# A change to a kernel

A Trainium2 kernel in raw Bass. Each change is traced through the code before it is run; then its result is given, and at the end why.

## The inputs

From the reference program:

~~~python
D_MODEL = 1024
BATCH = 1
SEQ = 512
DEPTH = 2
GRID_W = 64
CTX_LEN = 256
D_SSM = 512
D_FNET = 512
SSM_GROUP = 16
N_SSM_GROUPS = D_SSM // SSM_GROUP
STATE = 64
N_FNET_HEADS = 4
FNET_HEAD = D_FNET // N_FNET_HEADS
D_FF = 2816
N_MOD = 9
EPS = 1e-6
DT_MIN = 1e-3
DT_MAX = 1e-1
POS_BASE = 10000.0
kernel_name = "hybrid_s5_fnet_macaron_adaln_block"
_drawn_inputs = setup_inputs
def setup_inputs(seed: int = 0) -> dict:
    key = jax.random.key(seed)
    ks = jax.random.split(key, 24)
    f32 = jnp.float32
    D = D_MODEL
    G, P, H = N_SSM_GROUPS, STATE, SSM_GROUP
    nrm = lambda k, shape, s: jax.random.normal(k, shape, f32) * s
    n_idx = jnp.arange(P, dtype=f32)
    return {
        "x": nrm(ks[0], (BATCH, SEQ, D), 1.0),
        "c": nrm(ks[1], (BATCH, D), 1.0),
        "ctx": nrm(ks[2], (BATCH, CTX_LEN, D), 1.0),
        "c_ctx": nrm(ks[3], (D,), 1.0),
        "w_ada": nrm(ks[4], (DEPTH, D, N_MOD * D), 0.5 * D ** -0.5),
        "b_ada": nrm(ks[5], (DEPTH, N_MOD * D), 0.01),
        "norm_g": 1.0 + nrm(ks[6], (DEPTH, 6, D), 0.02),
        "ffn1_gu": nrm(ks[7], (DEPTH, D, 2 * D_FF), D ** -0.5),
        "ffn1_down": nrm(ks[8], (DEPTH, D_FF, D), D_FF ** -0.5),
        "ffn2_gu": nrm(ks[9], (DEPTH, D, 2 * D_FF), D ** -0.5),
        "ffn2_down": nrm(ks[10], (DEPTH, D_FF, D), D_FF ** -0.5),
        "w_in": nrm(ks[11], (DEPTH, D, D_SSM + D_FNET), D ** -0.5),
        "w_out": nrm(ks[12], (DEPTH, D_SSM + D_FNET, D), (D_SSM + D_FNET) ** -0.5),
        "ssm_lam_re": -0.5 + nrm(ks[13], (DEPTH, 2, G, P), 0.01),
        "ssm_lam_im": math.pi * n_idx + nrm(ks[14], (DEPTH, 2, G, P), 0.01),
        "ssm_log_dt": jax.random.uniform(ks[15], (DEPTH, 2, G), f32, math.log(DT_MIN), math.log(DT_MAX)),
        "ssm_b_re": nrm(ks[16], (DEPTH, 2, G, P, H), (2 * H) ** -0.5),
        "ssm_b_im": nrm(ks[17], (DEPTH, 2, G, P, H), (2 * H) ** -0.5),
        "ssm_c_re": nrm(ks[18], (DEPTH, 2, G, H, P), 2 ** -0.5),
        "ssm_c_im": nrm(ks[19], (DEPTH, 2, G, H, P), 2 ** -0.5),
        "ssm_d": nrm(ks[20], (DEPTH, D_SSM), 1.0),
        "w_glu": nrm(ks[21], (DEPTH, D_SSM, D_SSM), D_SSM ** -0.5),
        "w_fmix": nrm(ks[22], (DEPTH, N_FNET_HEADS, FNET_HEAD, FNET_HEAD), FNET_HEAD ** -0.5),
    }
def setup_inputs(seed=0):
    import zlib
    import numpy as np
    out = dict(_drawn_inputs(seed))
    spreads = {}
    factors = {'b_ada': 3.746, 'norm_g': 4.388, 'ssm_lam_re': 8.0}
    for name, (base, spread) in spreads.items():
        noise = np.random.default_rng([zlib.crc32(name.encode()), seed]).standard_normal(out[name].shape)
        drawn = base * np.exp(spread * noise) if base else spread * noise
        out[name] = __import__('jax').numpy.asarray(drawn.astype(out[name].dtype))
    for name, factor in factors.items():
        out[name] = (out[name] * factor).astype(out[name].dtype)
    return out
~~~

## The kernel

This version passes the check below. Parts that the changes do not touch are left out, as marked.

~~~python
import math
from contextlib import ExitStack
import numpy as np
import concourse.bass as bass
from concourse import mybir
DEPTH, D, SEQ, CTX = 2, 1024, 512, 256
TOK = SEQ + CTX
FF = 2816
KC = D // 128
FC = FF // 128
NMOD = 9
EPS = 1e-6
GRID_W = 64
DS = 512
HC = DS // 128
GH = 16
NST = 64
T8 = 8
NCH = TOK // T8
CCH = CTX // T8
NPAIR = 16
LD = 2 * NPAIR
QP = NPAIR // HC
QT = 2 * QP
QG = 2 * QP
STRIP = (2 * T8 - 1) * GH
# ... lines 27 to 29 left out
RIDE = 3
# ... lines 31 to 40 left out
def build(nc, x, c, ctx_in, c_ctx, w_ada, b_ada, norm_g, ffn1_gu, ffn1_down, ffn2_gu, ffn2_down, w_in, w_out,
          lam_re, lam_im, log_dt, b_re, b_im, c_re, c_im, ssm_d, w_glu, w_fmix,
# ... lines 43 to 46 left out
    def sb(name, shape, kb, dt=f32):
        return nc.alloc_sbuf_tensor_at(name, shape, dt, offset=BASE + int(kb * K))
    def sem(name):
        return stack.enter_context(nc.semaphore(name))
# ... lines 51 to 64 left out
    modraw = keep("modraw", [128, DEPTH * NMOD * KC, 2])
    gT = keep("gT", [128, DEPTH * 6 * KC])
    adaB = keep("adaB", [128, DEPTH * NMOD * KC])
# ... lines 68 to 70 left out
    skipD = keep("skipD", [128, 2, DEPTH, HC])
# ... lines 72 to 83 left out
    mask = sb("mask", [128, GH], 207.75)
    piv_low = keep("piv_low", [128, NPIV - 2, 2, LD])
    piv_top = sb("piv_top", [128, 2, LD], 207.5)
    assert small[0] <= 122, small[0]
    midH = sb("midH", [128, 4, TOK], 122, f32r)
    midL = sb("midL", [128, 4, TOK], 134, f32r)
    yT = sb("yT", [128, KC, TOK], 146)
    adaW = sb("adaW", [128, 2, KC, RIDE * 128], 170)
    sq = sb("sq", [128, KC, TOK], 170)
    sgate = sb("sgate", [128, 2, TOK], 194)
# ... lines 94 to 105 stand in the diff
    posC = sb("posC", [128, 4, GRID_W], 125.5)
    lamT = sb("lamT", [128, 2, 128], 127)
    lt = sb("lt", [128, 20, 2 * LD], 129)
    gV = sb("gV", [128, 2, QP, 128], 0)
    gVT = sb("gVT", [128, 2, QP, 128], 0)
    gW = sb("gW", [128, 2, QP, 128], 4)
    gt = sb("gt", [128, 2, QP, 128], 8)
    CTr = sb("CTr", [128, LD, GH], 12)
    CTi = sb("CTi", [128, LD, GH], 14)
    BbR = sb("BbR", [128, LD, GH], 16)
    BbI = sb("BbI", [128, LD, GH], 18)
    Bw = sb("Bw", [128, 2, 2, QP, 2 * GH], 20)
    strip = sb("strip", [128, 2, STRIP], 22)
    brow = sb("brow", [128, 2, LD, GH], 0)
# ... lines 120 to 123 left out
    dterm = sb("dterm", [128, 2, GH], 10)
# ... lines 125 to 148 left out
    W_d = scratch("W_d", [DEPTH, HC, 128, 2 * QT * 128])
    VT_d = scratch("VT_d", [DEPTH, HC, 128, 2 * QT * 128])
    E_d = scratch("E_d", [DEPTH, HC, 128, 2 * QT * NCH])
    strip_d = scratch("strip_d", [DEPTH, HC, 16, QG * STRIP])
    u_d = scratch("u_d", [DEPTH, HC, 128, TOK])
    y_d = scratch("y_d", [DEPTH, HC, 128, QG * NCH])
# ... lines 155 to 157 left out
    w_lo = sem("w_lo")
    w_used = sem("w_used")
    dve_chain, pool_chain = sem("dve_chain"), sem("pool_chain")
    counts = {"dve": 0, "pool": 0}
    def dlink(dve, ins):
        counts["dve"] += 1
        ins.then_inc(dve_chain, 1)
    def dsync(dve):
        dve.wait_ge(dve_chain, counts["dve"])
    def plink(pool, ins):
        counts["pool"] += 1
        ins.then_inc(pool_chain, 1)
        pool.wait_ge(pool_chain, counts["pool"])
    ada_first = [sem(f"ada_first{i}") for i in range(6)]
    ada_ready = [sem("ada_ready0"), sem("ada_ready1")]
    ada_step = [sem("ada_step0"), sem("ada_step1")]
    ada_used = sem("ada_used")
    ada_sums, fold_made = sem("ada_sums"), sem("fold_made")
    ada_rows = sem("ada_rows")
    ada_turned = sem("ada_turned")
    ada_taken = sem("ada_taken")
    unit = 0
    NPH = FC // 2
    FFN_COUNTS = {"down_ready": (KC - 1) * NPH, "gate_read": FC, "up_read": FC, "down_read": KC * (NPH + 1),
                  "mid_hi": FC, "mid_lo": FC}
    GEN_COUNTS = {"rows": 16 * 4, "ct_ps": 1, "ct": 1, "v_made": PIECES,
# ... lines 184 to 219 left out
    rows = sem("rows")
# ... lines 221 to 269 left out
    made = {"ffn": 0, "mix": 0, "post": 0, "pre": 0, "gen": 0, "spill": 0}
# ... lines 271 to 278 left out
    def make_ffn(tag, layer, gu, down, tok0, ride0, gen):
        nonlocal unit
        F = Section("ffn", FFN_COUNTS)
        F.tag, F.layer, F.tok0, F.ride0, F.base = tag, layer, tok0, ride0, unit
        unit += 6 * (FC // 2)
        F.late = [unit + 1, unit + 2]
        F.gen = Section("gen", GEN_COUNTS) if gen else None
        F.spill = make_spill() if gen else None
        F.late_rides = 0 if ride0 is None else 1
        F.slots = 3 if gen else 4
        F.gu = gu[layer].rearrange("(k p) n -> p k n", p=128)
        F.down = down[layer].rearrange("(f p) n -> p f n", p=128)
# ... lines 291 to 296 left out
    def make_pre(layer, k, tok0):
        N = Section("pre", {})
# ... lines 299 to 301 left out
    def make_mixer(tag, layer, gen):
        nonlocal unit
        M = Section("mix", MIX_COUNTS)
        M.tag, M.layer, M.base = tag, layer, unit
# ... lines 306 to 309 left out
        M.tok0 = CTX if layer == DEPTH - 1 else 0
# ... lines 311 to 327 left out
    pres = [pre_first] + [p[3] for p in plan[:-1]]
    for p, pre, N in zip(plan, pres, [None] + [p[2] for p in plan]):
        p[1].pre = pre
        p[1].post = p[2]
        p[1].next = p[3]
        pre.after = N
    NU = unit
    s_par, s_dt, s_xin, s_pos, s_id = sem("s_par"), sem("s_dt"), sem("s_xin"), sem("s_pos"), sem("s_id")
# ... lines 336 to 347 left out
    def load_unit(sp, n, src):
        if n >= RAW_SLOTS:
            sp.wait_ge(w_lo, n - RAW_SLOTS + 1)
# ... lines 351 to 361 left out
    def split_lo(dve, n):
# ... lines 363 to 365 left out
        nc.vector.tensor_tensor(wL[:, n % SPLIT_SLOTS, :], raw[:, n % RAW_SLOTS, :],
                                wH[:, n % SPLIT_SLOTS, :].bitcast(f32), ALU.subtract).then_inc(w_lo, 1)
# ... lines 368 to 373 left out
        return ins
    def project(tok0, slot, wpairs, xh, xl, shift=0):
        for i, (t0, w) in enumerate(halves(tok0)):
            t0 -= shift
            ins = three([(a, b, xh[:, k, t0:t0 + w], xl[:, k, t0:t0 + w]) for k, (a, b) in enumerate(wpairs)],
                        ps[:, 2 * slot + i, 0:w], True, True)
        return ins
# ... lines 381 to 387 stand in the diff
        order += [(k, u) for u in range(count) for k in range(lead, KC)]
        for k, u in order:
            if u == 0:
                pe.wait_ge(h_lo, KC * pre.nth + k + 1)
            wh, wl = wtile(base + u)
            for i, (t0, w) in enumerate(halves(pre.tok0)):
                ins = three([(wh[:, k, :], wl[:, k, :], hH[:, k, t0:t0 + w], hL[:, k, t0:t0 + w])],
# ... lines 395 to 400 stand in the diff
            load_unit(sp, F.base + i + 1, F.gu[:, :, FF + f * 128:FF + (f + 1) * 128])
        gate_up(0, 0)
        gate_up(1, 2)
        for s in range(NPH - 1):
            gate_up(2 * s + 2, 4 + 6 * s)
            gate_up(2 * s + 3, 6 + 6 * s)
            if s == 0 and F.gen:
                gen_sync(sp, F.layer, F)
            for j in range(2):
                load_unit(sp, F.base + 8 + 6 * s + j, F.down[:, 2 * s + j, :])
        for j in range(2):
            load_unit(sp, F.base + 6 * NPH - 2 + j, F.down[:, FC - 2 + j, :])
        if F.gen:
            sp.wait_ge(e_store, F.gen.n0["e_store"] + 16 * PIECES)
            sp.dma_start(fmixW[:], w_fmix[F.layer].rearrange("n p d -> p n d")).then_inc(fmix_in, 16)
# ... lines 416 to 422 stand in the diff
    AHEAD = 4
    def ride_at(F, s, j):
        q = 2 * s + j - F.late_rides
        return F.ride0 + q if F.ride0 is not None and q >= 0 else None
    def last_ride(F, s):
        return F.ride0 + FFN_RIDES - 1 if F.ride0 is not None and F.late_rides and s == NPH - 2 else None
# ... lines 429 to 435 stand in the diff
        done = ada_step[R % 2]
        before = STEPS * ((R - FIRST_RIDES) // 2)
        w = adaW[:, R % 2]
        stt, ts_ = nc.vector.scalar_tensor_tensor, nc.vector.tensor_scalar
        for i in range(first, last):
            k, v = i // 2, 1 - i % 2
            needed = before + (i if i < 4 else i - 1)
            if needed:
                dve.wait_ge(done, needed)
            if i == 0 and R > FIRST_RIDES:
                dve.wait_ge(ada_step[(R - 1) % 2], STEPS * ((R - 1 - FIRST_RIDES) // 2) + 4)
            if i == 0:
                dve.wait_ge(ada_ready[R % 2], 16 * ((R - FIRST_RIDES) // 2 + 1))
                ins = ts_(adaP[:], w[:, 0], siluC[:, 0, 0:1], None, ALU.mult)
            elif i == 1:
# ... lines 451 to 457 left out
    def block_sums(R):
        at = 0 if R >= FIRST_RIDES + FFN_RIDES else 40 * RIDE
        return modraw[:, at:at + 8 * RIDE, :].rearrange("p a b -> p (a b)")[:, (R % 2) * 24:(R % 2) * 24 + 24]
    def fold(R):
        at = 8 * RIDE if R >= FIRST_RIDES + FFN_RIDES else 28 * RIDE
        return modraw[:, at:at + 6 * RIDE, :].rearrange("p a b -> p (a b)")[:, 0:32]
# ... lines 464 to 468 left out
                dlink(dve, ins)
                dsync(dve)
        ins.then_inc(fold_made, 1)
    def ada_block_sums(dve, R):
        n = R - FIRST_RIDES
        dve.wait_ge(ada_step[R % 2], STEPS * (n // 2 + 1))
        if n >= 2:
# ... lines 476 to 486 stand in the diff
        ins.then_inc(ada_used, 1)
    def ada_turn(pe, R, bank, col):
        pe.wait_ge(ada_rows, R + 1)
        nc.tensor.transpose(ps[:, bank, col:col + 128], modrow[:], ident[:]).then_inc(ada_turned, 1)
    def take_rows(act, R, bank, col):
        act.wait_ge(ada_used, R + 1)
        if R >= 1:
            act.wait_ge(ada_turned, R)
        else:
            act.wait_ge(s_id, 5)
        for j in range(RIDE):
            ins = nc.scalar.activation(modrow[32 * j:32 * j + 2, :], ps[32 * j:32 * j + 2, bank, col:col + 128], ACT.Copy)
        ins.then_inc(ada_rows, 1)
    def take_turned(act, R, bank, col):
        act.wait_ge(ada_turned, R + 1)
        nc.scalar.activation(modraw[:, R * RIDE:(R + 1) * RIDE, :],
                             ps[:, bank, col:col + 32 * RIDE].rearrange("p (a b) -> p a b", b=32)[:, :, 0:2], ACT.Copy)\
            .then_inc(ada_taken, 1)
    def ada_columns(pe, R, bank, col):
        pe.wait_ge(ada_sums, R - FIRST_RIDES + 1)
        pe.wait_ge(fold_made, 1 + R // (FIRST_RIDES + FFN_RIDES))
        sums = block_sums(R).rearrange("p (v j q) -> p q j v", v=2, q=4)
        for q in range(4):
            ins = nc.tensor.matmul(ps[32 * q:32 * q + 32, bank, col:col + 2 * RIDE], fold(R), sums[:, q],
                                   start=True, stop=True)
        ins.then_inc(ada_used, 1)
    def take_columns(act, R, bank, col):
        act.wait_ge(ada_used, R + 1)
        for v in range(2):
            ins = nc.scalar.activation(modraw[:, R * RIDE:(R + 1) * RIDE, v],
                                       ps[:, bank, col:col + 2 * RIDE].rearrange("p (a b) -> p b a", b=2)[:, 1 - v],
                                       ACT.Copy)
        ins.then_inc(ada_taken, 1)
    def take_columns_late(dve, R, bank, col):
        dve.wait_ge(ada_used, R + 1)
        for v in range(2):
            ins = nc.vector.tensor_copy(modraw[:, R * RIDE:(R + 1) * RIDE, v],
                                        ps[:, bank, col:col + 2 * RIDE].rearrange("p (a b) -> p b a", b=2)[:, 1 - v])
        ins.then_inc(ada_taken, 1)
    def tile_slot(F, g):
        return g % F.slots
    def wait_tile(pe, F, g):
        if g < 4:
            pair, part = 0, g
        elif (g - 4) % 12 < 4 and g < 4 + 12 * (NPH - 1):
# ... lines 532 to 541 left out
    def ffn_tensor(pe, F, pre):
        def gate_up(i, g, ride):
            if g >= F.slots:
                wait_tile(pe, F, g - F.slots)
            if ride is not None:
                ada_columns(pe, ride, 2 * tile_slot(F, g), TOK // 2)
            n = F.base + i
            pe.wait_ge(w_lo, n + 1)
            wh, wl = wtile(n)
            project(F.tok0, tile_slot(F, g), [(wh[:, k, :], wl[:, k, :]) for k in range(KC)], hH, hL).then_inc(w_used, 1)
        def down(i, g, p, between=None):
            n = F.base + i
            pe.wait_ge(w_lo, n + 2)
# ... lines 555 to 557 left out
            for m in range(KC):
# ... lines 559 to 565 left out
                if m == 3 and between:
                    between()
                if m + 1 == LAST_RIDE_CHUNK and last_ride(F, p) is not None:
# ... lines 569 to 571 left out
        def last_down():
# ... lines 573 to 580 left out
            pe.wait_ge(w_lo, n + 1)
# ... lines 582 to 585 left out
            pe.wait_ge(w_lo, n + 2)
# ... lines 587 to 592 left out
            for h, (t0, w) in enumerate(halves(F.tok0)):
                for m in (KC - 2, KC - 1):
                    if h == 0:
                        wait_tile(pe, F, g + m - F.slots)
                    ins = three([(ah[:, m, :], al[:, m, :], midH[:, s0, t0:t0 + w], midL[:, s0, t0:t0 + w]),
                                 (bh[:, m, :], bl[:, m, :], midH[:, s0 + 1, t0:t0 + w], midL[:, s0 + 1, t0:t0 + w])],
                                ps[:, 2 * tile_slot(F, g + m) + h, 0:w], True, True)
                    if h < len(halves(F.tok0)) - 1:
                        ins.then_inc(half_ps, 1)
# ... lines 602 to 609 stand in the diff
                gate_up(4 + 6 * s + i, 4 + 12 * s + i, ride)
            piece = s - 1 if F.gen and 1 <= s <= PIECES else None
            down(8 + 6 * s, 8 + 12 * s, s, None if piece is None else lambda: gen_turn(pe, F.gen, piece))
            if F.gen and s == 0:
                gen_columns(pe, F.gen)
            if piece is not None:
                gen_lags(pe, F.gen, piece)
        last_down()
    def head_weights(pe, S):
        pe.wait_ge(fmix_in, S.n0["fmix_in"] + 32)
        pe.wait_ge(strip_taken, S.n0["strip_taken"] + PIECES)
        for n in range(HC):
            for a in range(2):
                col = (n % 2) * 256 + a * 128
                ins = nc.tensor.matmul(ps[:, 6 + n // 2, col:col + 128], headDft[:, a, :], fmixW[:, n, :], start=True,
                                       stop=True)
        ins.then_inc(cw_ps, 1)
    def ffn_scalar(act, F, N):
# ... lines 628 to 634 stand in the diff
        def gate(i, g, f, ride):
            act.wait_ge(w_used, F.base + i + 1)
            if ride is not None:
                take_columns(act, ride, 2 * tile_slot(F, g), TOK // 2)
                next_ride(ride + 2)
            if f >= 2:
                act.wait_ge(up_read, F.n0["up_read"] + f - 1)
            nc.scalar.activation(sb_pair(sgate[:, f % 2, :], F.tok0), ps_pair(tile_slot(F, g), F.tok0), ACT.Silu)\
                .then_inc(gate_read, 1)
            split_hi(act, F.base + i + 3)
        def up(i, f):
            act.wait_ge(up_read, F.n0["up_read"] + f + 1)
            nc.scalar.activation(midH[:, f % 4, F.tok0:TOK], midF[:, f % 2, F.tok0:TOK], ACT.Copy).then_inc(mid_hi, 1)
# ... lines 648 to 654 stand in the diff
                gate(i, 4 + 12 * s + 2 * j, f, ride_at(F, s, j))
                up(i + 1, f)
            piece = s - 1 if F.gen and 1 <= s <= PIECES else None
            if piece is not None:
                gen_take_turned(act, F.layer, F.gen, piece)
            split_hi(act, F.base + 8 + 6 * s + 3)
            split_hi(act, F.base + 9 + 6 * s + 3)
            if F.gen and s == 0:
                gen_take_columns(act, F.gen)
            if piece is not None:
# ... lines 665 to 669 left out
    def ffn_vector(dve, F):
        if F.ride0 == FIRST_RIDES + FFN_RIDES:
            make_fold(dve, F.ride0)
# ... lines 673 to 686 left out
        def down(i, g, p, ride=None, last=None, following=None):
            for m in range(KC):
# ... lines 689 to 694 left out
                if ride is not None and EARLY + m < STEPS:
                    ada_steps(dve, ride, EARLY + m, EARLY + m + 1)
                if following is not None and m >= KC - AHEAD:
                    ada_steps(dve, following, m - (KC - AHEAD), m - (KC - AHEAD) + 1)
                if last is not None and m < 4:
# ... lines 700 to 704 left out
                if last is not None and m == LAST_RIDE_CHUNK:
# ... lines 706 to 712 left out
        for j in range(2):
            if F.ride0 is not None and F.gen:
                ada_steps(dve, F.ride0, j * KC, (j + 1) * KC)
            split_lo(dve, F.base + 2 * j + 3)
            up(2 * j + 1, 2 * j + 1, j)
            if F.ride0 is not None and not F.gen:
                ada_steps(dve, F.ride0, j * KC, (j + 1) * KC)
        for s in range(NPH - 1):
            more = F.ride0 is not None and s < NPH - 2
            if F.ride0 is not None and 2 * s + 1 > F.late_rides:
                ada_steps(dve, ride_at(F, s, 1), AHEAD, STEPS)
            for j in range(2):
# ... lines 725 to 727 left out
                elif j and last_ride(F, s) is not None:
# ... lines 729 to 754 left out
    def gen_sync(sp, l, F):
        sp.wait_ge(x_spill, 16 * F.spill)
        sp.wait_ge(h_lo, KC * F.pre.nth + KC)
        for i, (bt, ct) in enumerate(((b_re, c_re), (b_im, c_im))):
            sp.dma_start(brow[:, i], bt[l].rearrange("d (q g) p h -> (g p) (d q) h", g=2)).then_inc(rows, 16)
            sp.dma_start(crow[:, i], ct[l].rearrange("d (q g) h p -> (g h) (d q) p", g=8)).then_inc(rows, 16)
    def gen_columns(pe, S):
        pe.wait_ge(rows, S.n0["rows"] + 16 * 4)
# ... lines 763 to 788 left out
    def gen_lags(pe, S, i):
# ... lines 790 to 801 left out
        def behind(half, a, dd, p):
            return gW[half, a, p, 16:128]
        def centre(half, a, dd, p):
            return (CTr, CTi)[a][half, dd * NPAIR + q * QP + p, :]
        if d == 0:
            lag_term(T8 * GH, STRIP, 0, 0, ahead, True, False)
            ins = lag_term(T8 * GH, STRIP, 1, 0, ahead, False, True)
        else:
            lag_term(0, 112, 0, 1, behind, True, False)
            lag_term(0, 112, 1, 1, behind, False, True)
# ... lines 812 to 816 left out
    def gen_take_lags(act, S, i):
        q, d = divmod(i, 2)
        act.wait_ge(tz_ps, S.n0["tz_ps"] + i + 1)
        if d == 0 and q:
            act.wait_ge(strip_store, S.n0["strip_store"] + 16 * QP * q)
        cols = slice(0, T8 * GH) if d else slice(T8 * GH, STRIP)
        nc.scalar.activation(strip[:, :, cols], ps[:, 6:8, cols], ACT.Copy).then_inc(strip_taken, 1)
    def spill_x(pool, S, pre):
        if pre.after:
            wait_x(pool, pre.after, POOL_CHUNKS[-1])
            wait_x(pool, pre.after, DVE_CHUNKS[-1])
# ... lines 828 to 834 stand in the diff
    def reload_x(pool):
        pool.dma_start(xT[:].rearrange("p k t -> p (k t)"), x_d).then_inc(x_back, 16)
    def gen_pool(pool, F):
        l, S = F.layer, F.gen
        tt = nc.gpsimd.tensor_tensor
        spill_x(pool, F, F.pre)
        plink(pool, nc.gpsimd.memset(Bw[:], 0.0))
        def level(i):
# ... lines 843 to 846 left out
        pool.wait_ge(rows, S.n0["rows"] + 16 * 4)
        fr, fi = (x[:, l * LD:(l + 1) * LD].unsqueeze(2).broadcast_to([128, LD, GH]) for x in (cfR, cfI))
        t1, t2 = (gt[:, i].rearrange("p a c -> p (a c)").rearrange("p (t h) -> p t h", h=GH) for i in range(2))
# ... lines 850 to 853 left out
        def four(x, t0):
            return x[:, t0:t0 + QP, :].unsqueeze(2).broadcast_to([128, QP, T8, GH])
        def powers(t, k0, k1, t0):
            c0 = l * LD + t0
            v = t[:, k0:k1 + 1, c0:c0 + QP] if k1 > k0 else t[:, k0:(k1 - 1 if k1 else None):-1, c0:c0 + QP]
            return v.rearrange("p k t -> p t k").unsqueeze(3).broadcast_to([128, QP, T8, GH])
        def tiles(x, a):
            return x[:, a].rearrange("p t (k h) -> p t k h", h=GH)
# ... lines 862 to 878 left out
        def state_out(i):
# ... lines 880 to 886 left out
            if d == 0:
                for a, b in ((0, BbR), (1, BbI)):
                    for dd in range(2):
                        t0 = dd * NPAIR + q * QP
                        plink(pool, nc.gpsimd.tensor_copy(Bw[:, a, dd, :, 0:GH], b[:, t0:t0 + QP, :]))
# ... lines 892 to 895 left out
        def skip_lag(q):
            pool.wait_ge(strip_taken, S.n0["strip_taken"] + 2 * q + 2)
            pool.wait_ge(v_made, S.n0["v_made"] + min(2 * q + 3, PIECES))
            plink(pool, tt(dterm[:], mask[:].unsqueeze(1).broadcast_to([128, 2, GH]),
                           skipD[:, :, l, q].unsqueeze(2).broadcast_to([128, 2, GH]), ALU.mult))
            at = strip[:, :, 112:128]
            plink(pool, tt(at, at, dterm[:], ALU.add))
            for p in range(QP):
                pool.dma_start(strip_d[l, q].rearrange("h (g w) -> h g w", g=QG)[:, 2 * p:2 * p + 2, :],
# ... lines 905 to 910 stand in the diff
            plink(pool, nc.gpsimd.memset(EG[:, 1, :, 0:1], 0.0))
            t0 = d * NPAIR + q * QP
            for j in range(NPIV):
                n = 1 << j
                w = min(n, NCH - n)
                er, ei = EG[:, 0, :, 0:w], EG[:, 1, :, 0:w]
                pr, pi = (x[:, t0:t0 + QP].unsqueeze(2).broadcast_to([128, QP, w]) for x in level(j))
# ... lines 918 to 983 left out
    def row_sums(pe, bank, squares, t0, t1, first, last):
        blocks = squares.rearrange("p (b q i) -> p q b i", q=4, i=32)
        b0, b1 = t0 // 128, t1 // 128
        for q in range(4):
            ins = nc.tensor.matmul(ps[32 * q:32 * q + 32, bank, 32 * b0:32 * b1], ones[:, 0:1].broadcast_to([128, 32]),
                                   blocks[:, q, b0:b1, :], start=first, stop=last)
        return ins
    def columns(dve, bank, tok0, dst):
        b = tok0 // 128
        return nc.vector.tensor_reduce(dst[:, b:6], ps[:, bank, 32 * b:192].rearrange("p (b i) -> p b i", i=32),
                                       mybir.AxisListType.X, ALU.max, apply_transpose=True)
    def spread_matmuls(pe, bank_ctx, bank_lat, tok0, columns):
        for b in range(tok0 // 128, TOK // 128):
            bank, col = (bank_ctx, b * 128) if b < 2 else (bank_lat, b * 128 - CTX)
            ins = nc.tensor.matmul(ps[:, bank, col:col + 128], columns[:, b:b + 1].broadcast_to([128, 128]), ident[:],
                                   start=True, stop=True)
        return ins
    def keep_clock(pe, count):
        for _ in range(count):
# ... lines 1003 to 1062 left out
    def add_shift(act, N, first=0, last=KC):
        for m in range(first, last):
            if m or N.tok0:
                act.wait_ge(h_tmp, KC * N.nth + m + 1)
            for t0, t1, v in token_segments(N.tok0):
                if m == 0 and N.tok0 == 0:
                    if v == CTXV:
                        act.wait_ge(h_tmp_ctx, N.nth + 1)
                    else:
                        act.wait_ge(h_tmp, KC * N.nth + 1)
                ins = nc.scalar.activation(hH[:, m, t0:t1], tmpN[:, m % 2, t0:t1], ACT.Identity,
                                           bias=coefS[:, m, v:v + 1])
                if m == 0 and N.tok0 == 0 and v == CTXV:
                    ins.then_inc(h_hi_ctx, 1)
            ins.then_inc(h_hi, 1)
# ... lines 1078 to 1166 left out
    def mix_sync(sp, M, pre):
# ... lines 1168 to 1182 left out
        def load_chunks(q):
            uv = u_d[l, q].rearrange("(g h) (t c) -> t h g c", g=QG, t=T8)
            sp.wait_ge(u_store[q % 2], M.n0[f"u_store{q % 2}"] + 16 * (q // 2 + 1))
            for t in range(T8):
                sp.dma_start(UC[q][t * GH:(t + 1) * GH, :, :], uv[t]).then_inc(set_u[q], 16)
        def load_outputs(q):
            sp.dma_start(Ws[q][:], quarter_scratch(W_d, l, q, 128)).then_inc(set_c[q], 16)
            sv = strip_d[l, q].rearrange("h (g w) -> h g w", w=STRIP)
            for t in range(T8):
                sp.dma_start(Tz[q][t * GH:(t + 1) * GH, :, :], sv[:, :, (T8 - 1 - t) * GH:(T8 - 1 - t) * GH + 128])\
                    .then_inc(set_c[q], 16)
        def load_y(q):
# ... lines 1195 to 1197 left out
            for g in range(QG):
                sp.dma_start(G[g * GH:(g + 1) * GH, q, 0:T].rearrange("h (t c) -> h t c", t=T8),
# ... lines 1200 to 1207 left out
        sp.wait_ge(h_lo, KC * pre.nth + KC)
# ... lines 1209 to 1243 left out
    def mix_pool(pool, M, pre):
        tt = nc.gpsimd.tensor_tensor
        spill_x(pool, M, pre)
# ... lines 1247 to 1278 left out
    def mix_tensor(pe, M, pre):
        l, tok0, c0 = M.layer, M.tok0, M.c0
        first_groups(pe, M.base, 2, pre)
        def proj(m):
            pe.wait_ge(proj_read, M.n0["proj_read"] + m - 1)
            pe.wait_ge(w_lo, M.base + m + 1)
# ... lines 1285 to 1287 left out
        def state_inputs(q):
# ... lines 1289 to 1294 left out
            for a in range(2):
                for t in range(QT):
                    for g2 in range(2):
                        rows = slice(g2 * NST, (g2 + 1) * NST)
                        bank, col = 4 + 2 * a + t // QP, (t % QP) * NCH
                        ins = nc.tensor.matmul(ps[rows, bank, col:col + NCH], VTs[q % 2][:, a, t, rows],
# ... lines 1301 to 1314 left out
        def tokens(n):
# ... lines 1316 to 1322 left out
            for v, bank, w, blocks in ((LAT, bl, SEQ, range(2, 6)), (CTXV, bc, CTX, range(b0, 2))):
                todo = [(b, a) for b in blocks for a in range(2)]
                for k, (b, a) in enumerate(todo):
# ... lines 1326 to 1329 left out
                    ins = nc.tensor.matmul(ps[:, bank, 0:w], PQ[:, n % 2, b, a, :], rhs, start=k == 0, stop=k == len(todo) - 1)
            ins.then_inc(f_ps, 1)
        def outputs(q):
# ... lines 1333 to 1345 left out
            for p in range(QP):
                cols = slice(p * NCH + c0, (p + 1) * NCH)
                for d in range(2):
                    t = d * QP + p
                    for a, part in ((0, SR[q]), (1, SI[q])):
                        for g2 in range(2):
                            rows = slice(g2 * NST, (g2 + 1) * NST)
                            ins = nc.tensor.matmul(ps[:, banks[g2], cols], Ws[q][rows, a, t, :], part[rows, t, c0:NCH],
# ... lines 1354 to 1371 left out
        def fourier_half(m):
# ... lines 1373 to 1375 left out
            elif m < 4:
# ... lines 1377 to 1380 left out
            pe.wait_ge(w_lo, M.base + n + 1)
# ... lines 1382 to 1386 left out
        def gate(m):
# ... lines 1388 to 1391 left out
            pe.wait_ge(w_lo, M.base + n + 1)
# ... lines 1393 to 1397 left out
        def state_half(m):
            i, n = 12 + m, 14 + m // 2
            wait_out(pe, M, i - 4)
            pe.wait_ge(w_lo, M.base + n + 1)
# ... lines 1402 to 1415 left out
        if not tok0:
            n = 17
            pe.wait_ge(w_lo, M.base + n + 1)
            for h in range(2):
                for m in (KC - 2, KC - 1):
# ... lines 1421 to 1425 left out
                    elif m == KC - 2:
                        ins.then_inc(os_ps, 1)
            ins.then_inc(w_used, 1)
    def wait_out(eng, M, i):
        if i < 6:
            eng.wait_ge(of_read, M.n0["of_read"] + i + 1)
        elif i < 10:
            eng.wait_ge(sig, M.n0["sig"] + i - 5)
        elif i < 12:
# ... lines 1435 to 1446 left out
    def out_done(eng, M, m, units, even, count):
        if m % 2:
            eng.wait_ge(w_used, M.base + units + m // 2 + 1)
        else:
            eng.wait_ge(even, count)
# ... lines 1452 to 1587 left out
    def mix_vector(dve, M, pre):
# ... lines 1589 to 1599 left out
        def turn(q):
            dve.wait_ge(b_read, M.n0["b_read"] + q + 1)
            dve.wait_ge(set_e[q % 2], M.n0["set_e"] + 16 * (q // 2 + 1))
            if q:
                dve.wait_ge(states, M.n0["states"] + q)
            zr, zi = ZI[q % 2][:, 0], ZI[q % 2][:, 1]
            er, ei = Es[q % 2][:, 0], Es[q % 2][:, 1]
            dlink(dve, tt(za[:], zr, er, ALU.mult))
            dlink(dve, tt(zc[:], zi, er, ALU.mult))
            dsync(dve)
            dlink(dve, tt(zi, zi, ei, ALU.mult))
            dlink(dve, tt(zr, zr, ei, ALU.mult))
            dsync(dve)
            dlink(dve, tt(za[:], za[:], zi, ALU.add))
            tt(zc[:], zc[:], zr, ALU.subtract).then_inc(turned, 1)
        def scan(q):
# ... lines 1616 to 1619 left out
            for t in range(QT):
                col = L0 + (t // QP) * NPAIR + q * QP + t % QP
                decay = r8[:, col:col + 1].broadcast_to([128, NCH])
# ... lines 1623 to 1646 left out
        for q in range(HC):
            turn(q)
# ... lines 1649 to 1693 left out
        for m in range(KC):
# ... lines 1695 to 1698 left out
                add_first_half(dve, M, KC - 2, out_tile(12 + KC - 2))
                add_first_half(dve, M, KC - 1, out_tile(12 + KC - 1))
                dve.wait_ge(os_ps, M.n0["os_ps"] + HC)
                add_second_half(dve, KC - 2, out_tile(12 + KC - 2), o_read)
                dve.wait_ge(w_used, M.base + 18)
                add_second_half(dve, KC - 1, out_tile(12 + KC - 1), o_read)
                break
            add_half(m)
# ... lines 1707 to 1731 stand in the diff
        nc.gpsimd.memset(modrow[:], 0.0).then_inc(s_id, 1)
        pool.wait_ge(s_id, 3)
        nc.gpsimd.affine_select(out=ident[:], in_=ident[:], compare_op=ALU.not_equal, fill=1.0, base=0,
                                pattern=[[-1, 128]], channel_multiplier=1).then_inc(s_id, 1)
        nc.gpsimd.memset(ones[:, 1:2], EPS).then_inc(s_id, 1)
        pool.wait_ge(s_id, 5)
        plink(pool, nc.gpsimd.tensor_tensor(mask[:], ident[:, 0:GH], ident[:, 32:32 + GH], ALU.add))
# ... lines 1739 to 1748 stand in the diff
        pe.wait_ge(s_par, 16 * 12)
        pe.wait_ge(s_dt, 1)
        nc.tensor.transpose(ps[:, 6, 0:128], prow[:, 0, :], ident[:])
        nc.tensor.transpose(ps[:, 6, 128:256], prow[:, 5, :], ident[:])
        nc.tensor.transpose(ps[:, 6, 256:352], prow[0:96, 1, :], ident[0:96, 0:96])
        nc.tensor.transpose(ps[:, 6, 384:416], prow[0:32, 4, :], ident[0:32, 0:32])
        for l in range(DEPTH):
            ins = nc.tensor.transpose(ps[:, 7, 128 * l:128 * l + 72], prow[0:72, 2 + l, :], ident[0:72, 0:72])
        ins.then_inc(s_parps, 1)
        pe.wait_ge(s_xin, 32)
        for m in range(KC):
            if m >= 2:
                pe.wait_ge(s_xctx, m - 1)
                pe.wait_ge(s_xlat, m - 1)
            for b in range(6):
                bank, col = (2 * (m % 2), b * 128) if b < 2 else (2 * (m % 2) + 1, b * 128 - CTX)
                ins = nc.tensor.transpose(ps[:, bank, col:col + 128], xin[:, b, m * 128:(m + 1) * 128], ident[:])
            ins.then_inc(s_xps, 1)
        pe.wait_ge(s_xctx, KC)
        pe.wait_ge(s_xlat, KC)
        pe.wait_ge(s_silu, 2)
# ... lines 1770 to 1787 stand in the diff
        nc.scalar.activation(lamT[:].rearrange("p a c -> p (a c)"), ps[:, 6, 0:256], ACT.Copy).then_inc(s_lam, 1)
        nc.scalar.activation(gT[:], ps[:, 6, 256:352], ACT.Copy).then_inc(s_parT, 1)
        nc.scalar.activation(adaB[:].rearrange("p (l m) -> p l m", l=DEPTH),
                             ps[:, 7, 0:256].rearrange("p (l m) -> p l m", l=DEPTH)[:, :, 0:72], ACT.Copy).then_inc(s_parT, 1)
        nc.scalar.activation(skipD[:].rearrange("p g l q -> p (g l q)"), ps[:, 6, 400:416], ACT.Copy).then_inc(s_parT, 1)
        for v in range(2):
            nc.scalar.activation(siluC[:, :, v], ps[:, 6, 384 + 8 * v:392 + 8 * v], ACT.Silu).then_inc(s_silu, 1)
        act.wait_ge(s_lam, 1)
        nc.scalar.activation(lt[:, 0, :], lamT[:, 1, 0:64], ACT.Exp).then_inc(s_trig, 1)
        nc.scalar.activation(r8[:], lamT[:, 1, 0:64], ACT.Exp, scale=float(T8)).then_inc(s_trig, 1)
        act.wait_ge(s_red, 1)
        nc.scalar.activation(lt[:, 3, :], lt[:, 2, :], ACT.Sin).then_inc(s_trig, 1)
        nc.scalar.activation(lt[:, 4, :], lt[:, 2, :], ACT.Sin, scale=0.5).then_inc(s_trig, 1)
        for m in range(KC):
            act.wait_ge(s_xps, m + 1)
            nc.scalar.activation(xT[:, m, 0:CTX], ps[:, 2 * (m % 2), 0:CTX], ACT.Copy).then_inc(s_xctx, 1)
# ... lines 1804 to 1821 stand in the diff
        tt(prow[:, 5, :].rearrange("p (g s) -> p g s", g=2), prow[:, 0, :].rearrange("p (g s) -> p g s", g=2),
           pdt[:, 2:4].unsqueeze(2).broadcast_to([128, 2, NST]), ALU.mult).then_inc(s_dt, 1)
        dve.wait_ge(s_lam, 1)
        ang = lamT[:, 1, 64:128]
        def d(ins):
            dlink(dve, ins)
            dsync(dve)
        d(ts_(lt[:, 1, :], ang, 1.0 / TWO_PI, MAGIC, ALU.mult, ALU.add))
# ... lines 1830 to 1835 left out
        make_fold(dve, FIRST_RIDES)
        for m in range(KC):
# ... lines 1838 to 1840 left out
            rows = SEQ // GRID_W
            if m < 4:
                pos = posR[:, m, :].unsqueeze(2).broadcast_to([128, rows, GRID_W])
            else:
                pos = posC[:, m - 4, :].unsqueeze(1).broadcast_to([128, rows, GRID_W])
# ... lines 1846 to 1863 left out
        for k in range(2, T8 + 1):
            a, b = (k + 1) // 2, k // 2
            product(LkR[:, k, :], LkI[:, k, :], LkR[:, a, :], LkI[:, a, :], LkR[:, b, :], LkI[:, b, :])
            if k == 5:
                flip_rows(dve, pres[0])
            elif k == 6:
                inverse_x(dve, pres[0])
# ... lines 1871 to 1894 left out
        dve.wait_ge(ada_taken, 2 * KC // RIDE + 1)
        coef_pre(dve, pres[0])
        pre_vector(dve, pres[0])
    def end_tensor(pe, N):
        wait_x(pe, N, POOL_CHUNKS[-1])
        wait_x(pe, N, DVE_CHUNKS[-1])
        for b in range(4):
            if b >= 2:
                pe.wait_ge(s_ocp, b - 1)
            for m in range(KC):
                bank = 4 + 2 * (b % 2) + m // 4
                ins = nc.tensor.transpose(ps[:, bank, (m % 4) * 128:(m % 4) * 128 + 128],
                                          xT[:, m, CTX + b * 128:CTX + (b + 1) * 128], ident[:])
            ins.then_inc(s_ops, 1)
    def end_scalar(act, N):
        for b in range(4):
            act.wait_ge(s_ops, b + 1)
            bank = 4 + 2 * (b % 2)
            nc.scalar.activation(ostage[:, b, :], ps[:, bank:bank + 2, :].rearrange("p b c -> p (b c)"), ACT.Copy)\
# ... lines 1914 to 1919 left out
    with stack:
        block = stack.enter_context(nc.Block())
        @block.sync
        def _(sp):
            start_sync(sp)
            for (kind, S, _, _), pre in zip(plan, pres):
                (ffn_sync if kind == "ffn" else lambda e, s: mix_sync(e, s, pre))(sp, S)
            end_sync(sp)
        @block.gpsimd
        def _(pool):
            start_pool(pool)
            for (kind, S, N, nxt), pre in zip(plan, pres):
                if kind == "mix":
                    mix_pool(pool, S, pre)
                elif S.gen:
# ... lines 1935 to 1938 left out
        def _(pe):
            start_tensor(pe)
            for (kind, S, N, nxt), pre in zip(plan, pres):
                (ffn_tensor if kind == "ffn" else mix_tensor)(pe, S, pre)
# ... lines 1943 to 1947 left out
        def _(act):
            start_scalar(act)
            add_shift(act, pres[0], 1)
            for kind, S, N, nxt in plan:
                (ffn_scalar if kind == "ffn" else mix_scalar)(act, S, N)
                post_scalar(act, N, S)
                if nxt:
                    square_x(act, nxt, lambda m: wait_x(act, N, m))
                    root(act, rstdX, nxt.tok0, nxt.nth, cols_x, sd_x)
                    add_shift(act, nxt)
            end_scalar(act, plan[-1][2])
        @block.vector
        def _(dve):
            start_vector(dve)
            for (kind, S, N, nxt), pre in zip(plan, pres):
                if kind == "ffn":
                    ffn_vector(dve, S)
                else:
                    mix_vector(dve, S, pre)
# ... lines 1967 to 1971 left out
_INS = ['x', 'c', 'ctx', 'c_ctx', 'w_ada', 'b_ada', 'norm_g', 'ffn1_gu', 'ffn1_down', 'ffn2_gu', 'ffn2_down',
        'w_in', 'w_out', 'ssm_lam_re', 'ssm_lam_im', 'ssm_log_dt', 'ssm_b_re', 'ssm_b_im', 'ssm_c_re', 'ssm_c_im',
        'ssm_d', 'w_glu', 'w_fmix']
def shape_tables():
# ... lines 1976 to 1985 left out
    def rows(m):
# ... lines 1987 to 1991 left out
    lat = np.stack([rows(cl), rows(-sl)])
    cx = np.stack([rows(cc), rows(-sc)], axis=1)
# ... lines 1994 to 2009 left out
~~~

## The check

Each version is built for the chip and then run in the instruction-level simulator with its race detector on. The run must end, and the outputs must be finite and agree with the reference within bounds. A version can fail by a data race, a semaphore race, a deadlock, NaN or inf, wrong values, a read of memory that it has not written, or a refusal by the build. The simulator fills memory that was never written with NaN and refuses most reads of bytes that still belong to an earlier tile.

## Change 1, to the kernel above

~~~diff
--- before.py
+++ after.py
@@ -94,12 +94,12 @@
     midF = sb("midF", [128, 2, TOK], 200)
     tmpN = sb("tmpN", [128, 2, TOK], 200)
     adaP = sb("adaP", [128, RIDE * 128], 206)
-    modrow = sb("modrow", [128, 128], 206)
+    modrow = sb("modrow", [128, 128], 84)
     sumY = sb("sumY", [128, TOK], 194)
     xin = sb("xin", [128, 6, D], 146)
     sq_first = sb("sq_first", [128, KC, TOK], 146)
     ada_early = [adaW[:, 0], adaW[:, 1]] + [sb(f"ada_early{i}", [128, KC, RIDE * 128], 24 + 12 * i)[:] for i in range(4)]
-    ada_early += ada_early[0:2]
+    ada_early += [sb(f"ada_mid{i}", [128, KC, RIDE * 128], 122 + 12 * i)[:] for i in range(2)]
     prow = sb("prow", [128, 6, 128], 122)
     pdt = sb("pdt", [128, 4], 125)
     posR = sb("posR", [128, 4, SEQ // GRID_W], 125.25)
@@ -381,7 +381,7 @@
     def wtile(n, cols=128):
         s = n % SPLIT_SLOTS
         return (wH[:, s, :].rearrange("p (k c) -> p k c", c=cols), wL[:, s, :].rearrange("p (k c) -> p k c", c=cols))
-    def first_groups(pe, base, count, pre):
+    def first_groups(pe, base, count, pre, behind=None):
         pe.wait_ge(w_lo, base + count)
         lead = KC - 3
         order = [(k, u) for k in range(lead) for u in range(count)]
@@ -395,6 +395,8 @@
                             ps[:, 2 * u + i, 0:w], k == 0, k == KC - 1)
             if k == KC - 1:
                 ins.then_inc(w_used, 1)
+                if behind:
+                    behind(u)
     def ffn_sync(sp, F):
         def gate_up(f, i):
             load_unit(sp, F.base + i, F.gu[:, :, f * 128:(f + 1) * 128])
@@ -416,7 +418,7 @@
             sp.dma_start(headDft[:], dft_head).then_inc(fmix_in, 16)
     RIDES = NMOD * KC // RIDE
     FIRST_RIDES = 8
-    COEF_RIDES = 2 * KC // RIDE + 1
+    START_RIDES = 6
     FFN_RIDES = 20
     LAST_RIDE_CHUNK = 5
     EARLY = 10
@@ -429,7 +431,7 @@
     def ada_source(layer, ride_in_layer):
         return w_ada[layer].rearrange("(k p) n -> p k n", p=128)[:, :, bass.ds(ride_in_layer * (RIDE * 128), RIDE * 128)]
     def ada_dma(act, R):
-        act.wait_ge(ada_used, R - 1)
+        act.wait_ge(ada_used, R - 1 if R >= FIRST_RIDES + 2 else R - FIRST_RIDES + 1)
         act.dma_start(adaW[:, R % 2, :, :], ada_source(*divmod(R, RIDES))).then_inc(ada_ready[R % 2], 16)
     STEPS = 2 * KC
     def ada_steps(dve, R, first, last):
@@ -476,11 +478,9 @@
             dve.wait_ge(ada_used, R - 1)
         nc.vector.tensor_reduce(block_sums(R), adaW[:, R % 2, 0:2].rearrange("p k (b i) -> p (k b) i", i=32),
                                 mybir.AxisListType.X, ALU.add, apply_transpose=True).then_inc(ada_sums, 1)
-    def ada_ride(pe, R, bank, col, between=None):
+    def ada_ride(pe, R, bank, col):
         pe.wait_ge(ada_first[R % 6], 16 * (R // 6 + 1))
         for k in range(KC):
-            if between and k == KC // 2:
-                between()
             for j in range(RIDE):
                 ins = nc.tensor.matmul(ps[32 * j:32 * j + 2, bank, col:col + 128], siluC[:, k, :],
                                        ada_early[R][:, k, j * 128:(j + 1) * 128], start=k == 0, stop=k == KC - 1)
@@ -602,8 +602,17 @@
                     elif m == KC - 2:
                         ins.then_inc(down_ready, 1)
             ins.then_inc(w_used, 2)
-        first_groups(pe, F.base, 3, pre)
+        def late_rides(u):
+            if u == 0:
+                for R in range(START_RIDES, FIRST_RIDES):
+                    ada_ride(pe, R, R, 0)
+            elif u == 1:
+                ada_turn(pe, START_RIDES, START_RIDES, 128)
+        begins = F.ride0 == FIRST_RIDES
+        first_groups(pe, F.base, 3, pre, late_rides if begins else None)
         gate_up(3, 3, None)
+        if begins:
+            ada_turn(pe, FIRST_RIDES - 1, FIRST_RIDES - 1, 128)
         for s in range(NPH - 1):
             for i in range(4):
                 ride = ride_at(F, s, i // 2) if i % 2 == 0 else None
@@ -628,7 +637,7 @@
         def next_ride(R):
             if R < F.ride0 + FFN_RIDES:
                 ada_dma(act, R)
-        if F.ride0 is not None:
+        if F.ride0 is not None and F.ride0 != FIRST_RIDES:
             act.wait_ge(h_lo, KC * F.pre.nth + KC)
             next_ride(F.ride0)
             next_ride(F.ride0 + 1)
@@ -648,7 +657,17 @@
             split_hi(act, F.base + i + 3)
         for j in range(2):
             gate(2 * j, 2 * j, j, None)
+            R = START_RIDES + j
+            if F.ride0 == FIRST_RIDES:
+                if j == 0:
+                    take_rows(act, R, R, 0)
+                    act.wait_ge(ada_used, FIRST_RIDES)
+                else:
+                    take_turned(act, R, R, 128)
             up(2 * j + 1, j)
+            if F.ride0 == FIRST_RIDES and j == 0:
+                take_rows(act, R + 1, R + 1, 0)
+                take_turned(act, R, R, 128)
         for s in range(NPH - 1):
             for j in range(2):
                 i, f = 4 + 6 * s + 2 * j, 2 + 2 * s + j
@@ -828,7 +847,6 @@
         else:
             pool.wait_ge(s_xctx, KC)
             pool.wait_ge(s_xlat, KC)
-            pool.wait_ge(ada_first[(FIRST_RIDES - 1) % 6], 32)
         pool.dma_start(x_d, xT[:].rearrange("p k t -> p (k t)")).then_inc(x_spill, 16)
         pool.wait_ge(x_spill, 16 * S.spill)
         pool.wait_ge(h_lo, KC * pre.nth + KC)
@@ -905,6 +923,8 @@
                                strip[32 * p:32 * p + GH]).then_inc(strip_store, 16)
         def phases(i):
             q, d = divmod(i, 2)
+            if i == 0:
+                pool.wait_ge(ada_turned, FIRST_RIDES)
             if i:
                 pool.wait_ge(e_store, S.n0["e_store"] + 16 * i)
             plink(pool, nc.gpsimd.memset(EG[:, 0, :, 0:1], 1.0))
@@ -1707,25 +1727,10 @@
             if m % 2 and m < KC - 1:
                 split_lo(dve, M.base + 17 + m // 2)
     def start_sync(sp):
-        rows = "l d (q g) p -> (l d q) (g p)"
-        sp.dma_start(prow[0:64, 0, :], lam_re.rearrange(rows, g=2)).then_inc(s_par, 16)
-        sp.dma_start(prow[64:128, 0, :], lam_im.rearrange(rows, g=2)).then_inc(s_par, 16)
-        sp.dma_start(prow[0:96, 1, :], norm_g.rearrange("l i (m p) -> (l i m) p", p=128)).then_inc(s_par, 16)
-        for l in range(DEPTH):
-            sp.dma_start(prow[0:72, 2 + l, :], b_ada[l].rearrange("(m p) -> m p", p=128)).then_inc(s_par, 16)
-        sp.dma_start(prow[0:8, 4, :], c.rearrange("a (m p) -> (a m) p", p=128)).then_inc(s_par, 16)
-        sp.dma_start(prow[8:16, 4, :], c_ctx.rearrange("(m p) -> m p", p=128)).then_inc(s_par, 16)
-        sp.dma_start(prow[16:24, 4, :], ssm_d.rearrange("l (m p) -> (l m) p", p=128)).then_inc(s_par, 16)
-        swapped = prow[24:32, 4, :].rearrange("r (p g h) -> r p g h", g=2, h=GH)
-        dv = ssm_d.rearrange("l (q p g h) -> g (l q) p h", p=QP, g=2, h=GH)
-        for g in range(2):
-            sp.dma_start(swapped[:, :, g, :], dv[1 - g]).then_inc(s_par, 16)
-        for h in range(2):
-            sp.dma_start(pdt[64 * h:64 * h + 64, 0:2], log_dt.rearrange("l d (q g) -> (l d q) g", g=2)).then_inc(s_par, 16)
+        sp.dma_start(xin[:, 0:2, :], ctx_in[0].rearrange("(b p) d -> p b d", p=128)).then_inc(s_xin, 16)
+        sp.dma_start(xin[:, 2:6, :], x[0].rearrange("(b p) d -> p b d", p=128)).then_inc(s_xin, 16)
         sp.dma_start(posR[:], pos_row).then_inc(s_pos, 16)
         sp.dma_start(posC[:], pos_col).then_inc(s_pos, 16)
-        sp.dma_start(xin[:, 0:2, :], ctx_in[0].rearrange("(b p) d -> p b d", p=128)).then_inc(s_xin, 16)
-        sp.dma_start(xin[:, 2:6, :], x[0].rearrange("(b p) d -> p b d", p=128)).then_inc(s_xin, 16)
     def start_pool(pool):
         nc.gpsimd.memset(ident[:], 0.0).then_inc(s_id, 1)
         nc.gpsimd.memset(ones[:], 1.0).then_inc(s_id, 1)
@@ -1739,10 +1744,10 @@
         plink(pool, nc.gpsimd.tensor_tensor(mask[:], mask[:], ident[:, 64:64 + GH], ALU.add))
         plink(pool, nc.gpsimd.tensor_tensor(mask[:], mask[:], ident[:, 96:96 + GH], ALU.add))
         for R in range(FIRST_RIDES):
-            if R == 2:
+            if R == 0:
                 pool.wait_ge(s_xin, 32)
-            if R >= 6:
-                pool.wait_ge(ada_used, R - 5)
+            if R == START_RIDES:
+                pool.wait_ge(w_lo, 1)
             pool.dma_start(ada_early[R], ada_source(0, R)).then_inc(ada_first[R % 6], 16)
     def start_tensor(pe):
         pe.wait_ge(s_id, 5)
@@ -1770,18 +1775,32 @@
         pe.wait_ge(s_parT, 3)
         pe.wait_ge(s_lam, 1)
         pre_tensor(pe, pres[0])
-        for R in range(FIRST_RIDES):
+        for R in range(START_RIDES):
             if R == 2:
                 pre_spread(pe, pres[0])
             if R >= 4:
                 pe.wait_ge(ada_rows, R - 3)
-            turn = lambda: ada_turn(pe, R - 1, 4 + (R - 1) % 2, 128 * ((R - 1) // 2))
-            ada_ride(pe, R, R % 4, 0, turn if R == COEF_RIDES else None)
-            if R and R != COEF_RIDES:
-                turn()
-        ada_turn(pe, FIRST_RIDES - 1, 4 + (FIRST_RIDES - 1) % 2, 128 * ((FIRST_RIDES - 1) // 2))
-        pe.wait_ge(ada_taken, FIRST_RIDES)
+            ada_ride(pe, R, R % 4, 0)
+            if R:
+                ada_turn(pe, R - 1, 4 + (R - 1) % 2, 128 * ((R - 1) // 2))
+        ada_turn(pe, START_RIDES - 1, 4 + (START_RIDES - 1) % 2, 128 * ((START_RIDES - 1) // 2))
+        pe.wait_ge(ada_taken, START_RIDES)
     def start_scalar(act):
+        rows = "l d (q g) p -> (l d q) (g p)"
+        act.dma_start(prow[0:64, 0, :], lam_re.rearrange(rows, g=2)).then_inc(s_par, 16)
+        act.dma_start(prow[64:128, 0, :], lam_im.rearrange(rows, g=2)).then_inc(s_par, 16)
+        act.dma_start(prow[0:96, 1, :], norm_g.rearrange("l i (m p) -> (l i m) p", p=128)).then_inc(s_par, 16)
+        for l in range(DEPTH):
+            act.dma_start(prow[0:72, 2 + l, :], b_ada[l].rearrange("(m p) -> m p", p=128)).then_inc(s_par, 16)
+        act.dma_start(prow[0:8, 4, :], c.rearrange("a (m p) -> (a m) p", p=128)).then_inc(s_par, 16)
+        act.dma_start(prow[8:16, 4, :], c_ctx.rearrange("(m p) -> m p", p=128)).then_inc(s_par, 16)
+        act.dma_start(prow[16:24, 4, :], ssm_d.rearrange("l (m p) -> (l m) p", p=128)).then_inc(s_par, 16)
+        swapped = prow[24:32, 4, :].rearrange("r (p g h) -> r p g h", g=2, h=GH)
+        dv = ssm_d.rearrange("l (q p g h) -> g (l q) p h", p=QP, g=2, h=GH)
+        for g in range(2):
+            act.dma_start(swapped[:, :, g, :], dv[1 - g]).then_inc(s_par, 16)
+        for h in range(2):
+            act.dma_start(pdt[64 * h:64 * h + 64, 0:2], log_dt.rearrange("l d (q g) -> (l d q) g", g=2)).then_inc(s_par, 16)
         act.wait_ge(s_par, 16 * 12)
         nc.scalar.activation(pdt[:, 2:4], pdt[:, 0:2], ACT.Exp).then_inc(s_exp, 1)
         act.wait_ge(s_parps, 1)
@@ -1804,18 +1823,16 @@
         act.wait_ge(s_xctx, KC)
         square_x(act, pres[0], lambda m: act.wait_ge(s_xlat, m + 1))
         root(act, rstdX, pres[0].tok0, pres[0].nth, cols_x, sd_x)
-        for R in range(FIRST_RIDES):
-            if R == FIRST_RIDES - 1:
-                add_shift(act, pres[0], 0, 1)
-            if R != COEF_RIDES:
-                take_rows(act, R, R % 4, 0)
+        for R in range(START_RIDES):
+            take_rows(act, R, R % 4, 0)
             if R:
                 take_turned(act, R - 1, 4 + (R - 1) % 2, 128 * ((R - 1) // 2))
-            if R == COEF_RIDES:
-                take_rows(act, R, R % 4, 0)
             if R < SPLIT_SLOTS:
                 split_hi(act, R)
-        take_turned(act, FIRST_RIDES - 1, 4 + (FIRST_RIDES - 1) % 2, 128 * ((FIRST_RIDES - 1) // 2))
+        take_turned(act, START_RIDES - 1, 4 + (START_RIDES - 1) % 2, 128 * ((START_RIDES - 1) // 2))
+        add_shift(act, pres[0], 0, 1)
+        ada_dma(act, FIRST_RIDES)
+        ada_dma(act, FIRST_RIDES + 1)
     def start_vector(dve):
         tt, ts_, stt = nc.vector.tensor_tensor, nc.vector.tensor_scalar, nc.vector.scalar_tensor_tensor
         dve.wait_ge(s_exp, 1)
~~~

### Trace

1. Hunks in order.
- SBUF names: `modrow` moves from 206 to 84. Rides 6 and 7 get `ada_mid` at 122 and 134 instead of `adaW`.
- `first_groups`: new callback `behind(u)`.
- `COEF_RIDES` becomes `START_RIDES = 6`.
- `ada_dma`: wait on `ada_used` loosened for R = 8, 9.
- `ada_ride`: `between` dropped.
- `ffn_tensor`: rides 6 and 7 and their turns, banks 6 and 7.
- `ffn_scalar`: opening `ada_dma` skipped for the first FFN. `take_rows` and `take_turned` of 6 and 7 added.
- `spill_x`: one `ada_first` wait removed. `phases(0)`: wait `ada_turned >= 8` added.
- `start_sync`/`start_scalar`: parameter DMAs move to the ACT queue.
- `start_pool`: wait for `s_xin` at R=0; rides 6 and 7 wait `w_lo >= 1`.
- `start_tensor`/`start_scalar`: six rides, then `ada_dma` of 8 and 9.

2. Sizes. One early ride is 8*384*4 = 12288 bytes, 12 KiB. `ada_mid0` fills 122..134 and `ada_mid1` 134..146, the bytes of `midH` and `midL`. `ada_mid0` also covers `prow` (122..125), `pdt`, `posR`, `posC`, `lamT` and `lt` (20*64*4 = 5 KiB, 129..134). The total grows by nothing.

3. Can DMA 6 overwrite live start-up data? Pool issues it after `pool.wait_ge(w_lo, 1)`, which `split_lo(dve, 0)` increments on the Vector queue. PE's reads of `prow` precede `s_parps`, which ACT awaits before `s_lam`, which DVE awaits. ACT's reads of `pdt` precede `s_exp`. ACT's Exp and Sin on `lamT` and `lt` feed `s_trig`. The DVE uses of `posR`, `posC` and `lt` stand in `start_vector`. The call to `split_lo` of unit 0 is in lines left out. If it follows the last `lt` product, the strict FIFO of VectorE that the Trainium skill gives covers this. No printed line puts it earlier.

4. Who next writes 122..146? ACT's `up(1, 0)` writes `midH[:, 0]`. In front of it stands `act.wait_ge(ada_used, FIRST_RIDES)`, so both rides have been read. The `midL` split needs `midH` first, so it follows. Closed.

5. `ada_first` sharing. Ride 6 uses semaphore 0 at 32, ride 7 semaphore 1 at 32. Earlier waits were `ada_used >= 1` and `>= 2`; now both hang on `w_lo >= 1`. Can DMA 7's increments meet the wait of ride 1 for 16? `split_hi(act, 0)` follows `take_rows(0)`, which waits `ada_used >= 1`; that orders ride 0's wait before DMA 6. Ride 1's wait is ordered before DMA 7 only if `split_lo(0)` stands behind something that implies `ada_used >= 2`, such as `dve.wait_ge(ada_taken, 6)`. Its position is left out. This remains a possible semaphore race, not shown by a printed line.

6. `adaW` reuse by rides 8 and 9. ACT issues them at the end of `start_scalar`. R=8 waits `ada_used >= 1`, R=9 waits `>= 2`; rides 0 and 1 were the readers of `adaW[:, 0]` and `[:, 1]`. R=10 waits 9, R=11 waits 10, as before. The dropped `h_lo` wait guards `sq` (170..194), but the first squares go to `sq_first` at 146..170. Closed by the name of `sq_first`.

7. `modrow`. At 206 it would share bytes with `adaP`, which DVE writes in `ada_steps` of ride 8 while rows 6 and 7 are still being turned. At 84 its 512 bytes need a tenant that starts later; `phases` guards its `EG` memset with `pool.wait_ge(ada_turned, FIRST_RIDES)`. The allocations near 84 are left out, so further tenants cannot be checked. The zero memset goes through the same name, and rows 32j..32j+1 are the only later writes, so no unwritten row reaches the transpose.

8. Start rides. R=0..5 use banks R%4. R=4 waits `ada_rows >= 1`, R=5 waits `>= 2`. Turn R-1 waits `ada_rows >= R`. Turns alternate banks 4 and 5; turn 3 waits rows 4, which ACT produces after `take_turned(1)`. ACT's last is `take_turned(5)`, `ada_taken` = 6. That meets DVE's wait of 2*8//3 + 1 = 6 and PE's `START_RIDES`. `add_shift(..., 0, 1)` now follows, so its wait on `h_tmp` comes after everything DVE needs. Closed.

9. PE in the first FFN. With gen, `slots` is 3: tiles use banks 0..5, leaving 6 and 7. u=0 finishes after all eight `h_lo`, so DVE readers of any normalising spread are finished. Rides 6 and 7 then write banks 6 and 7, giving `ada_used` 7 and 8. u=1 finishes, `ada_turn(6)` waits `ada_rows >= 7`. u=2 follows, then `gate_up(3)`, then `ada_turn(7)` waits `ada_rows >= 8`.

10. ACT against that. `gate(0)` needs `w_used` 1; it issues `split_hi(3)`. `take_rows(6)` waits `ada_used >= 7` and `ada_turned >= 6`; both come without ACT. It then waits `ada_used >= 8`. `up(1, 0)` waits `up_read`, which needs u=1, issued before PE's turn 6. `take_rows(7)` waits `ada_turned >= 7`: its turn needs `ada_rows` 7, already given. `take_turned(6)` follows. `gate(2)` needs u=2, issued after turn 6. `take_turned(7)` needs `gate_up(3)`: slot 0's reads and `w_lo` of unit 3. DVE runs `split_lo(3)` before `up(1)`, and `gate(0)` supplied its high half. DVE's `ada_steps` for ride 8 needs only the DMA already issued. No cycle is found.

11. Bank collisions. `take_rows(6)` reads bank 6 while ride 7 writes bank 7. Turn 6 writes bank 6 only after `ada_rows` 7. `take_rows(7)` reads bank 7 before turn 7, by `ada_rows` 8. `gen_columns` follows the first `down`, which needs both `midH` tiles; `up(3, 1)` is behind `take_turned(7)` on ACT. Closed, on bank granularity as the Trainium skill asks.

12. Values. Rides 6 and 7 write `modraw` rows 18..23; ride 8's folds and sums sit at 84 and 120 upward. `ada_taken` reaches 7, 8, then 9 in order. The consumer of rows 16..23 is the FFN's post step, whose coefficient lines are left out; DVE reaches `down` only after later `mid_hi`, which ACT gives behind `take_turned(7)`.

13. Moved DMAs and removed wait. The parameters go on ACT, a legal HWDGE issuer, with the same twelve increments of 16 and `s_par` wait of 192. The local `rows` in `start_scalar` hides no semaphore used there. `spill_x` needs only `xT`, held by `s_xctx`/`s_xlat`; ride 6 and 7 DMAs do not touch it.

14. Weighing. Nothing printed fails for certain. The remaining risk is step 5's shared `ada_first[1]`, then unseen tenants at 84. The riskiest new access is `ada_mid` over `midH`, closed by `act.wait_ge(ada_used, FIRST_RIDES)`. The forecast is a pass.

Verdict before the run: it passes the check (chance of passing: 70 in 100).

### Result

The version failed with a semaphore race.

~~~text
SemaphoreRace: Pool (I-1088) increments semaphore 109:ada_first1 from 16 to 32 and is not ordered after PE (I-3846)'s wait for it >= 16, which can be met by Pool (I-1081) (incremented it to 16) and also by this update: on hardware the wait may pass after either.
~~~

## Trying a fix

Step 5 found it: the message's `ada_first1` from 16 to 32 is ride 7's DMA, met by ride 1's PE wait for 16. `w_lo >= 1` does not imply `ada_used >= 2`. Pool must again wait for each reused semaphore's ride before issuing, as the dropped line did.

~~~diff
--- before.py
+++ after.py
@@ -1749,4 +1749,6 @@
             if R == START_RIDES:
                 pool.wait_ge(w_lo, 1)
+            if R >= START_RIDES:
+                pool.wait_ge(ada_used, R - START_RIDES + 1)
             pool.dma_start(ada_early[R], ada_source(0, R)).then_inc(ada_first[R % 6], 16)
     def start_tensor(pe):
~~~

Ride 7's DMA now waits for `ada_used >= 2`, which PE gives only after ride 1's wait for 16; ride 6 explicitly waits for 1. Rides 0 and 1 need neither later DMA, so no cycle arises, and the `w_lo` wait still guards the start-up bytes. No memory moves. What remains is a fault the first one hid: a later reader of `lt` behind `split_lo` of unit 0, or another tenant near 84. Chance of passing: 80 in 100.

The patched version passed the check.

The run confirms that ordering Pool's DMA 7 behind `ada_used >= 2` cures the race, and that neither feared second fault shows in the check; the patched version was not run on a chip. "Pool must again wait for each reused semaphore's ride" is too strong: ride 6 was already ordered, and one semaphore per ride in `ada_first` would also do.

## Why change 1 failed

An increment that the wait did not count but that could also meet it must be ordered after that wait or after the increments it counted. Before the change, `pool.wait_ge(ada_used, R - 5)` gave this for both reuses.

A chip could be harmed (not run). By the Trainium skill's DMA page, two DMAs in flight on one semaphore can fill a wait early; no printed line orders ride 1's landing first, so PE could read `adaW[:, 1]` half loaded.

The trace in hindsight. Step 5 found the right semaphore and the right pair, then wrote "This remains a possible semaphore race, not shown by a printed line." Step 14 turned that into "Nothing printed fails for certain" and a pass. It let an unseen position of `split_lo` supply the missing order, and counted only a certain failure; the check refuses an increment that could also meet the wait merely for being ordered neither after that wait nor after the increments it counted.

The printed diff pointed to the fault: the deleted `if R >= 6:` and `pool.wait_ge(ada_used, R - 5)` were the printed edge to `ada_used >= 2`, while `split_hi(act, R)` behind `take_rows` gives only `ada_used >= 1` for unit 0.

Step 14's second doubt, other tenants at 84, is no fault the check finds: the patched version keeps `modrow` there and passes.

To carry over. When a change replaces a wait in front of a DMA whose semaphore is shared by index modulo a count, check for every reuse that the new wait implies that the earlier wait on that semaphore has passed, or that the increments which that wait counts have arrived; a chain that covers the first reuse may not cover the second.
